# A change to a kernel

A Trainium2 kernel in raw Bass. Each change is traced through the code before it is run; then its result is given, and at the end why.

## The inputs

From the reference program:

~~~python
D_MODEL = 1024
BATCH = 1
SEQ = 256
DEPTH = 2
CHUNK = 64
EPS = 1e-6
HEAD_DIM = 64
ATTN_WIDTH = D_MODEL // 2
ATTN_HEADS = ATTN_WIDTH // HEAD_DIM
ROPE_DIM = HEAD_DIM // 4
ROPE_THETA = 500000.0
IDX_HEADS = 4
IDX_DIM = 64
IDX_SCALE = (IDX_DIM ** -0.5) * (IDX_HEADS ** -0.5)
TOPK_MAX = 256
QBLOCK = 64
CONV_WIDTH = D_MODEL // 2
CONV_GROUPS = 8
CONV_K = 3
N_BRANCH = 2
MLP_HIDDEN = 4 * D_MODEL
PROJ_SIZES = (ATTN_WIDTH, ATTN_WIDTH, ATTN_WIDTH, IDX_HEADS * IDX_DIM, IDX_DIM, IDX_HEADS,
              CONV_WIDTH, CONV_WIDTH, CONV_WIDTH, N_BRANCH * D_MODEL)
IN_COLS = sum(PROJ_SIZES)
DEPTH_2 = 1
N_HEADS_A = 8
N_KV_A = 2
GROUP_A = N_HEADS_A // N_KV_A
N_HEADS_B = 8
WINDOW = 128
WIN_BLOCK = 128
T5_BUCKETS = 32
T5_MAX_DIST = 128
GRID_W = 64
NA_ROWS = 8
NA_COLS = 16
PEER_HEADS = 8
PEER_KEYS = 128
N_EXPERTS = PEER_KEYS * PEER_KEYS
PEER_QDIM = 256
PEER_HALF = PEER_QDIM // 2
PEER_TOPK = 16
PEER_CHUNK = 128
NEG = -1e30
W_QA = N_HEADS_A * HEAD_DIM
def setup_inputs(seed=0):
    out = dict(first_inputs(seed))
    for name, value in second_inputs(seed + 1).items():
        if name != "x":
            out[name + "_2"] = value
    return out
def setup_inputs(seed=0):
    import zlib
    import numpy as np
    out = dict(_drawn_inputs(seed))
    spreads = {}
    factors = {'norm1_g_2': 4.387,
     'sink_a_2': 64.0,
     'out_norm_a_2': 58.667,
     'out_norm_b_2': 51.328,
     'final_g_2': 23.235,
     'norm2_g_2': 13.419}
    for name, (base, spread) in spreads.items():
        noise = np.random.default_rng([zlib.crc32(name.encode()), seed]).standard_normal(out[name].shape)
        drawn = base * np.exp(spread * noise) if base else spread * noise
        out[name] = __import__('jax').numpy.asarray(drawn.astype(out[name].dtype))
    for name, factor in factors.items():
        out[name] = (out[name] * factor).astype(out[name].dtype)
    return out
~~~

## The kernel

This version passes the check below. Parts that the changes do not touch are left out, as marked.

~~~python
import math
import numpy as np
from contextlib import ExitStack
import concourse.bass as bass
from concourse import mybir
F32 = mybir.dt.float32
F32R = mybir.dt.float32r
U32 = mybir.dt.uint32
ALU = mybir.AluOpType
ACT = mybir.ActivationFunctionType
AX = mybir.AxisListType
ENG = mybir.EngineType
P = 128
T, D = 256, 1024
NT, KD = T // P, D // P
LAYERS = 2
H, DH = 8, 64
W = H * DH
KW = W // P
# ... lines 20 to 25 left out
ROPE, ROPE_THETA = DH // 4, 500000.0
# ... lines 27 to 30 left out
PH, PK, PT = 8, 128, 16
# ... lines 32 to 38 left out
PIECE = 1024
RING = 4
# ... lines 41 to 49 left out
FIRST = PH * SEL_PIECES + RING
assert KH - 4 == ADA_PER_LAYER * KD + 4 and KD % ADA_RING == 0
class Line:
    def __init__(self, eng, sem):
        self.eng, self.sem, self.n, self.seen = eng, sem, 0, {}
    def wait(self, *marks):
        for mark in marks:
            if mark is None:
                continue
            sem, value = mark
            if isinstance(value, int):
                if self.seen.get(sem.name, 0) >= value:
                    continue
                self.seen[sem.name] = value
            self.eng.wait_ge(sem, value)
    def done(self, instruction):
        instruction.then_inc(self.sem, 1)
        self.n += 1
        return self.sem, self.n
    def go(self, marks, method, *args, **kw):
        self.wait(*marks)
        return self.done(method(*args, **kw))
    def restart(self):
        self.n, self.seen = 0, {}
def build(nc, stream, x_in, gains2, gain_cols, conv_w, w_ada, b_ada, c_cols, kept_in, rope_in, na_mask_in,
          t5_in, t5_hot, rpb_pad, sinks, sub_keys, gain_out, out):
    ctx = ExitStack()
    with ctx:
        def sb(c, name, shape, dt=F32):
            return c.enter_context(nc.sbuf_tensor(name, shape, dt))
        def sem(name):
            return ctx.enter_context(nc.semaphore(name))
# ... lines 82 to 87 left out
        w_hi = sb(ctx, "w_hi", [P, RING, PIECE], F32R)
        w_lo = sb(ctx, "w_lo", [P, RING, PIECE], F32R)
        u_hi = sb(ctx, "u_hi", [P, KD, T], F32R)
# ... lines 91 to 95 left out
        gains = kept[:, 2 * P + PT:].rearrange("p (g k) -> p g k", g=2 * LAYERS)
        first_gain = gains[:, 0, :]
        st = sb(ctx, "st", [P, 10, NT])
# ... lines 99 to 102 left out
        bank = [ctx.enter_context(nc.psum_tensor(f"bank{i}", [P, 512], F32)) for i in range(8)]
        landed = [sem(f"landed{i}") for i in range(RING)]
        s_hi = sem("s_hi")
        s_split = sem("s_split")
        s_used = sem("s_used")
# ... lines 108 to 111 left out
        s_t5, s_t5w, s_t5b, s_na, s_gain2, s_sink, s_naw, s_sk = (sem(n) for n in (
# ... lines 113 to 124 left out
        s_t5c = sem("s_t5c")
# ... lines 126 to 136 left out
        PE = Line(nc.tensor, sem("s_pe"))
        AC = Line(nc.scalar, sem("s_ac"))
        VE = Line(nc.vector, sem("s_ve"))
        lines = (PE, AC, VE)
        compute = bass.OrderedEngineSet([ENG.PE, ENG.Activation, ENG.DVE])
        V, S, M, G = nc.vector, nc.scalar, nc.tensor, nc.gpsimd
        at = {"piece": 0, "quads": 0}
        bank_marks = [[None, None], [None, None]]
        def dyn(k):
            return at["quads"] * k
        def split_hi(c):
            s = c % RING
            nc.scalar.wait_ge(landed[s], dyn(16) + 16 * (c // RING + 1))
            if c >= RING:
                nc.scalar.wait_ge(s_used, dyn(RING) + (c - RING + 1))
            nc.scalar.activation(w_hi[:, s, :], raw[:, s, :], ACT.Copy).then_inc(s_hi, 1)
        def split_lo(c):
            s = c % RING
            nc.vector.wait_ge(s_hi, dyn(RING) + (c + 1))
            nc.vector.tensor_tensor(w_lo[:, s, :], raw[:, s, :], w_hi[:, s, :].bitcast(F32),
                                    ALU.subtract).then_inc(s_split, 1)
        def split(c):
            split_hi(c)
            split_lo(c)
        def next_piece(last=False):
# ... lines 162 to 165 left out
            nc.tensor.wait_ge(s_split, dyn(RING) + (c + 1))
            return c % RING
        def used(instruction):
            instruction.then_inc(s_used, 1)
            return s_used, dyn(RING) + at["piece"]
        def mm3(o, lh, ll, rh, rl, start, stop):
            M.matmul(o, lh, rh, start=start, stop=False, skip_group_check=True)
            M.matmul(o, lh, rl, start=False, stop=False, skip_group_check=True)
            return M.matmul(o, ll, rh, start=False, stop=stop, skip_group_check=True)
        def piece_b(o, rhs_hi, rhs_lo, kt=KD, parts=1, last=False, ready=None):
            s = next_piece(last)
            for part in range(parts):
                for k in range(kt):
                    if ready is not None:
                        PE.wait(*ready[k])
                    col = (part * kt + k) * P
# ... lines 182 to 184 left out
        def two_pieces(outs, ready):
            slots = [next_piece(), next_piece()]
            n = dyn(RING) + at["piece"]
            for k in range(KD):
                PE.wait(*ready[k])
                w = slice(k * P, (k + 1) * P)
                for o, s in zip(outs, slots):
                    i = mm3(o, w_hi[:, s, w], w_lo[:, s, w], u_hi[:, k, :], u_lo[:, k, :], k == 0, k == KD - 1)
                    if k == KD - 1:
                        i.then_inc(s_used, 1)
            return (s_used, n - 1), (s_used, n)
        def piece_a(o, lhs, ks, width, first, final, banks=()):
            s = next_piece()
            for j, k in enumerate(ks):
                for tt in range(NT):
# ... lines 200 to 202 left out
                    for n in range(width // 512):
                        col = j * width + n * 512
# ... lines 205 to 216 left out
        norm_late, junk_mark, got_sums = [], [None], [None]
        free = {}
        def take(i):
            PE.wait(*free.get(i, ()))
        def keep_clock(b, n):
            for _ in range(n):
                M.matmul(bank[b][:, :], one_r[:, 0:1].to_broadcast([P, P]), one_r[:, 0:1].to_broadcast([P, 512]),
                         start=True, stop=True, skip_group_check=True)
        def transposes(b, sources, marks):
            take(b)
            PE.wait(*marks)
# ... lines 228 to 230 left out
        def split_bank(src, hi, lo, mark, extra=()):
            m = AC.go((mark, *extra), S.activation, hi, src, ACT.Copy)
            return VE.go((m, mark), V.tensor_tensor, lo, src, hi.bitcast(F32), ALU.subtract), m
        def root(ss, n, m, width=1):
            v, minus_half, y, t = (ss[:, j, 0:n] for j in (1, 2, 3, 4))
            guess = ROOT_GUESS + 0.5 * math.log2(width) * 2 ** 23
            m1 = VE.go((m,), V.tensor_scalar, y.bitcast(U32), v.bitcast(U32), -0.5, guess, ALU.mult, ALU.add)
            m = VE.go((m,), V.tensor_scalar, minus_half, v, -0.5 / width, None, ALU.mult)
            VE.wait(m1)
            marks = [m] * n
            for _ in range(3):
                for i in range(n):
                    c = slice(i, i + 1)
                    marks[i] = VE.go((marks[i],), V.scalar_tensor_tensor, t[:, c], y[:, c], minus_half[:, c], y[:, c],
                                     ALU.mult, ALU.mult)
                for i in range(n):
                    c = slice(i, i + 1)
                    marks[i] = VE.go((marks[i],), V.scalar_tensor_tensor, y[:, c], t[:, c], 1.5, y[:, c],
                                     ALU.add, ALU.mult)
            return marks[n - 1]
        def squares(src, junk, row, marks, tt):
            for n in range(2):
                cols = slice(n * 512, (n + 1) * 512)
                m = AC.go((marks[tt][n], junk_mark[0]), S.activation, junk, src[:, tt, cols], ACT.Square,
                          accum_out=st[:, row + n, tt:tt + 1])
                junk_mark[0] = m
            return m
        def token_roots(m):
            m = VE.go((m,), V.scalar_tensor_tensor, st[:, 1, :], st[:, 5, :], D * EPS, st[:, 6, :], ALU.add, ALU.add)
            return root(st, NT, m, D)
        def add_chunk(x, tt, n, scale=None):
            b = 2 * tt + n
            cols = x[:, tt, n * 512:(n + 1) * 512]
            if scale is None:
                m = VE.go((bank_marks[tt][n],), V.tensor_tensor, cols, cols, bank[b][:, :], ALU.add)
            else:
                m = VE.go((bank_marks[tt][n], scale[1]), V.scalar_tensor_tensor, cols, bank[b][:, :],
                          scale[0][:, tt:tt + 1], cols, ALU.mult, ALU.add)
            free[b] = (m,)
            return m
        def held_pieces(count, lhs, acc, steps, whole=False, ahead=True):
# ... lines 272 to 274 left out
            for tt in range(NT):
                for n in range(2):
                    cols = slice(n * 512, (n + 1) * 512)
                    for j in range(count):
                        if tt == n == 0 and j:
                            nc.tensor.wait_ge(s_split, dyn(RING) + (c + j + 1))
# ... lines 281 to 283 left out
                        if tt + n == NT:
                            i.then_inc(s_used, 1)
# ... lines 286 to 288 left out
        def added_and_turned(count, lhs, acc, x, gain, first_bank, scale=None):
            marks, turned, ready = [[None, None], [None, None]], {}, []
            turn_bank = (first_bank, 9 - first_bank, 6, 7, 0, 1, 2, 3)
            def turn(k, tt):
                if tt == 0:
                    take(turn_bank[k])
                PE.wait(marks[tt][k // 4], (s_kept, 16))
                i = M.transpose(bank[turn_bank[k]][:, tt * P:(tt + 1) * P], x[:, tt, k * P:(k + 1) * P], ident)
                if tt == NT - 1:
                    turned[k] = PE.done(i)
            def lower(k):
                src = bank[turn_bank[k]][:, 0:T]
                m1 = AC.go((turned[k],), S.activation, u_hi[:, k, :], src, ACT.Copy, scale=gain[:, k:k + 1])
                m = VE.go((m1, turned[k]), V.scalar_tensor_tensor, u_lo[:, k, :], src, gain[:, k:k + 1],
                          u_hi[:, k, :].bitcast(F32), ALU.mult, ALU.subtract)
                free[turn_bank[k]] = (m1, m)
                ready.append((m1, m))
            def steps():
                marks[0][0] = add_chunk(x, 0, 0, scale)
# ... lines 308 to 317 stand in the diff
            splits = held_pieces(count, lhs, acc, steps())
            for k in range(4):
                turn(k, 1)
            for k in range(4, 7):
                turn(k, 0)
            for k in range(4):
                lower(k)
            for k in range(4, 7):
                turn(k, 1)
            turn(7, 0)
            turn(7, 1)
            for k in range(4, KD):
# ... lines 330 to 337 stand in the diff
            return [[bank[0][:, :], bank[1][:, :]], [bank[2][:, :], bank[3][:, :]]]
        SAME_GROUP = [slice(h, h + 2) for h in range(0, H, 2)]
        SAME_PARITY = [slice(h, h + 3, 2) for h in (0, 1, 4, 5)]
        def attention(tt, nk, q, k, v, bias, bias_mark, buf, o, marks, pairs, sink=None):
            p, pt = buf["p"], buf["pt"]
            mx, nm, sm, ri, es = (buf["rows"][:, j, :] for j in range(5))
            for hp in range(H // 2):
                sbank = buf["score_banks"][hp]
                take(sbank)
                PE.wait(*marks)
                for e, h in enumerate(range(H)[pairs[hp]]):
                    i = M.matmul(bank[sbank][:, e * nk:(e + 1) * nk], q(h), k(h), start=True, stop=True,
                                 skip_group_check=True)
# ... lines 351 to 368 left out
            for h in range(H):
                m1 = AC.go((m,), S.activation, p[:, h, 0:nk], p[:, h, 0:nk], ACT.Exp,
                           bias=nm[:, h:h + 1], accum_out=sm[:, h:h + 1])
# ... lines 372 to 380 left out
            for kt in range(nk // P):
                for g in range(2):
# ... lines 383 to 386 left out
                    src = bank[b][:, :].rearrange("p (h n) -> p h n", h=4)
# ... lines 388 to 397 left out
            PE.wait(*buf["pt_marks"].values())
# ... lines 399 to 420 left out
        xn = sb(ph1, "xn", [P, NT, D])
# ... lines 422 to 429 left out
        gate1 = sb(ph1, "gate1", [P, D])
        gcol = sb(ph1, "gcol", [P, 2, KD])
        acol = sb(ph1, "acol", [P, 4, KD])
# ... lines 433 to 461 left out
        for tt in range(NT):
# ... lines 463 to 467 left out
        def load_piece(i, s):
            nc.sync.wait_ge(s_split, i * RING + (s + 1 - RING))
# ... lines 470 to 476 left out
        hot = buf["p"][0:DH, 0:2, :].rearrange("p a n -> p (a n)")
        t5 = buf["p"][0:DH, 2, 0:H]
        t5_row = buf["p"][0:H, 3:5, :].rearrange("p a n -> p (a n)")
        G.wait_ge(s_x[1], 16)
        G.dma_start(hot, t5_hot).then_inc(s_t5, 16)
        G.dma_start(t5, t5_in).then_inc(s_t5, 16)
# ... lines 483 to 487 left out
        G.wait_ge(s_t5c, 1)
        G.dma_start(t5_dram.rearrange("a (h n) -> (a h) n", h=H), t5_row).then_inc(s_t5w, 16)
        def after_piece(n):
            G.wait_ge(s_used, n)
# ... lines 492 to 511 left out
        def store_ada(g):
# ... lines 513 to 515 left out
            G.dma_start(ada_dram[g:g + 1, :], b_ada[g:g + 1, :], accum_op=ALU.add).then_inc(s_biased, 16)
# ... lines 517 to 525 left out
        x_marks = [[(s_x[tt], 16)] * 2 for tt in range(NT)]
        space_junk = work[:, :, :].rearrange("p a n -> p (a n)")
        ones = VE.go((), V.memset, one[:, :], 1.0)
        ones = VE.go((ones,), V.tensor_copy, one_r[:, :], one[:, :])
        PE.wait(ones)
        keep_clock(4, 20)
# ... lines 532 to 540 stand in the diff
            m = VE.go((m1, i, (s_kept, 16)), V.scalar_tensor_tensor, u_lo[:, k, :], bank[b][:, 0:T],
                      first_gain[:, k:k + 1], u_hi[:, k, :].bitcast(F32), ALU.mult, ALU.subtract)
            free[b] = (m1, m)
            u_ready.append((m1, m))
        for c in range(1, AHEAD):
            split(c)
        for tt in range(NT):
            got_sums[0] = squares(x, space_junk, 5, x_marks, tt)
        for layer in range(LAYERS):
            U = (u_hi, u_lo)
            got = {}
            def main_part():
# ... lines 553 to 585 left out
                for tt in range(NT):
                    mv = AC.go((m, got["rm"]), S.activation, v_sb[:, tt, :], bank[tt][:, :], ACT.Copy,
                               scale=rm[:, 0, tt:tt + 1])
# ... lines 589 to 632 left out
                def sigmoid_part(f, m):
                    got["gate"] = AC.go((m,), S.activation, gate[:, f:f + 2, :], gate[:, f:f + 2, :], ACT.Tanh,
                                        scale=0.5)
# ... lines 636 to 659 left out
            def rope_of(name, dst, f, parts, b):
                n = parts * T
                d = dst[:, :] if name == "ik" else dst[:, f:f + 2, :].rearrange("p a n -> p (a n)")
                PE.wait(got[name, f], (s_rope, 32))
                VE.wait((s_rope, 32))
# ... lines 665 to 674 left out
            def rope_of_ik():
                b = 6
                PE.wait(got["ik", 0], got["iw"], (s_rope, 32))
                VE.wait((s_rope, 32))
# ... lines 679 to 690 left out
            def side_part():
# ... lines 692 to 695 left out
                diag = score[:, 0, :].rearrange("p (t n) -> p t n", t=NT)
                for tt in range(NT):
                    m = VE.go((got["rm"],), V.tensor_scalar, diag[:, tt, :], ident, rm[:, 0, tt:tt + 1],
# ... lines 699 to 702 left out
                take(6)
                PE.wait(m)
                for tt in range(NT):
                    i = M.matmul(bank[6][:, tt * P:(tt + 1) * P], one[:, 0:1].to_broadcast([P, P]),
                                 diag[:, tt, :], start=True, stop=True, skip_group_check=True)
                t = PE.done(i)
                m = VE.go((t,), V.tensor_copy, R, bank[6][:, 0:T])
# ... lines 710 to 721 stand in the diff
                    i = M.transpose(bank[6][:, tt * 32:tt * 32 + 32], ikT[DH:DH + 32, tt * P:(tt + 1) * P],
                                    ident[DH:DH + 32, DH:DH + 32])
                t = got["iw"] = PE.done(i)
                for tt in range(NT):
                    iw_m = VE.go((t, got["rm"]), V.tensor_scalar, iw[:, tt, :],
                                 bank[6][:, tt * 32:tt * 32 + IH], rm[:, 1, tt:tt + 1],
                                 DH ** -0.5 * IH ** -0.5, ALU.mult, ALU.mult)
                free[6] = (iw_m,)
# ... lines 730 to 733 left out
                for tt in range(NT):
                    nk = (tt + 1) * P
                    PE.wait(got["iq", 0, "r"], got["ik", 0, "r"])
                    b = (2, 3)
                    for h in range(IH):
# ... lines 739 to 742 left out
                        i = M.matmul(bank[bb][:, (h // 2) * nk:(h // 2 + 1) * nk],
                                     iqT[r0:r0 + DH, h // 2, tt * P:(tt + 1) * P],
                                     ikT[r0:r0 + DH, 0:nk], start=True, stop=True,
                                     skip_group_check=True)
# ... lines 747 to 749 left out
                    for h in range(IH):
                        src = bank[b[h % 2]][:, (h // 2) * nk:(h // 2 + 1) * nk]
# ... lines 752 to 754 left out
                        if h:
                            m = VE.go((m,), V.tensor_tensor, sc, sc, work[:, 0, 0:nk], ALU.add)
                    free[b[0]] = free[b[1]] = (m,)
                    yield
                    m = VE.go((m,), V.memset, score[0:CHUNK, tt, nk - CHUNK:nk], OUT_OF_BLOCK)
                    src = sc
                    for r in range(TOPK // 8):
                        m = VE.go((m,), V.max, top8[:, :], src)
                        dst = work[:, r % 2, 0:nk]
                        m = VE.go((m,), V.match_replace, dst, top8[:, :], src, TAKEN)
                        src = dst
                        if r % 4 == 3 or tt and r % 2:
                            yield
                    bs = sbias[:, tt, 0:nk]
# ... lines 769 to 774 stand in the diff
                rope_of("k", kT, 2, 2, 6)
                yield
                rope_of("q", qT, 0, 2, 7)
                yield
                rope_of("q", qT, 2, 2, 6)
                yield
                VE.wait((s_t5w, 16))
                ready = [got[n, f, "r"] for n in "qk" for f in (0, 2)] + [got["v"]]
# ... lines 783 to 803 left out
            PE.wait(*got["o"], *got["y"])
            merged, u_marks = [], []
            def split_merged(g):
                src = cc[:, g % 2, :].rearrange("p (a n) -> p a n", a=2)
# ... lines 808 to 813 left out
            for g in range(KD // 2):
# ... lines 815 to 823 left out
                m = VE.go((ma, got["gate"], got.get(("cc", e))), V.scalar_tensor_tensor, cc[:, e, :],
                          g0, 1.0, bank[pb][:, :], ALU.add, ALU.mult)
                free[pb] = (m,)
                m1 = VE.go((mc,), V.scalar_tensor_tensor, rot[:, e, :], g1, 1.0, bank[pc][:, :],
                           ALU.add, ALU.mult)
                free[pc] = (m1,)
                m = VE.go((m, m1), V.tensor_tensor, cc[:, e, :], cc[:, e, :], rot[:, e, :], ALU.add)
                merged.append(m)
                if g:
                    split_merged(g - 1)
            split_merged(KD // 2 - 1)
            acc = acc_banks()
            held = 2
            for k in range(KD - held):
# ... lines 838 to 850 stand in the diff
                if not first:
                    nc.scalar.wait_ge(s_act, (tile - 2) * 3 + 3)
                nc.scalar.activation(relu[:, q, :], bank[4 + q][:, 0:T], ACT.Relu).then_inc(s_relu, 1)
                nc.vector.wait_ge(s_relu, tile + 1)
                nc.vector.tensor_tensor(relu[:, q, :], relu[:, q, :], bank[4 + q][:, 0:T],
                                        ALU.mult).then_inc(s_act, 1)
                nc.vector.wait_ge(s_act, tile * 3 + 1)
                if not first and own is None:
                    nc.vector.wait_ge(s_used, m[1] + 1)
# ... lines 860 to 862 left out
            def down(q, tile, first):
# ... lines 864 to 871 left out
            def ada_piece(g, k):
# ... lines 873 to 880 left out
                else:
                    nc.vector.wait_ge(s_ada, n)
                    nc.vector.scalar_tensor_tensor(total, ada_raw[:, k % ADA_RING, :], c_act[:, k:k + 1], total,
                                                   ALU.mult, ALU.add).then_inc(s_ada, 1)
            def ada_split(g):
# ... lines 886 to 888 left out
                nc.scalar.activation(ada_hi, total, ACT.Copy).then_inc(s_ahi, 1)
                nc.vector.wait_ge(s_ahi, n + 1)
                nc.vector.tensor_tensor(ada_lo, total, ada_hi.bitcast(F32), ALU.subtract).then_inc(s_alo, 1)
            def ada_sum(g):
# ... lines 893 to 895 left out
                for half in range(2):
                    cols = slice(half * 512, (half + 1) * 512)
                    M.matmul(bank[6 + half][:, :], ones, ada_hi[:, cols], start=True, stop=False,
                             skip_group_check=True)
                    i = M.matmul(bank[6 + half][:, :], ones, ada_lo[:, cols], start=False, stop=True,
                                 skip_group_check=True)
                i.then_inc(s_asum, 1)
                nc.scalar.wait_ge(s_asum, n + 1)
                nc.scalar.wait_ge(s_free, n + 1)
                for half in range(2):
                    i = nc.scalar.activation(ada_row[:, half * 512:(half + 1) * 512], bank[6 + half][0:1, :],
                                             ACT.Copy)
                i.then_inc(s_row, 1)
# ... lines 909 to 914 stand in the diff
            up(0, tile0 + 2)
            acc = acc_banks()
            down(0, tile0, True)
            up(1, tile0 + 3)
            take(6), take(7)
# ... lines 920 to 922 left out
            with nc.Fori(0, ADA_PER_LAYER, engines=compute) as g:
                at["quads"], at["piece"] = quads + g * (2 * KD // RING), base
# ... lines 925 to 939 left out
            if layer < LAYERS - 1:
                down(1, tile0 + KH - 3, False)
            nc.tensor.wait_ge(s_act, (tile0 + KH) * 3)
            for b in (4, 5):
                free[b] = ((s_act, (layer + 1) * KH * 3),)
            for b in (6, 7):
                free[b] = ((s_row, (layer + 1) * ADA_PER_LAYER),)
            last_tiles = [(a_hi, a_lo, 1), (o_hi, o_lo, 0), (o_hi, o_lo, 1)]
            if layer < LAYERS - 1:
                last_tiles.pop(0)
            last_downs = (len(last_tiles), lambda j, tt: [a[:, last_tiles[j][2], tt * P:(tt + 1) * P] for a in last_tiles[j][0:2]],
# ... lines 951 to 957 stand in the diff
        mx_hi, mx_lo = sb(ph1b, "mx_hi", [P, KD, T], F32R), sb(ph1b, "mx_lo", [P, KD, T], F32R)
        p2 = sb(ph1b, "p2", [P, H, T])
        bias_a, bias_b = sb(ph1b, "bias_a", [P, H, BIAS_W]), sb(ph1b, "bias_b", [P, H, BIAS_W])
        na_mask = sb(ph1b, "na_mask", [P, GRID_W])
        sink = sb(ph1b, "sink", [P, H])
        ob_sb = sb(ph1b, "ob_sb", [P, NT, W])
        rows2 = sb(ph1b, "rows2", [P, 5, H])
# ... lines 965 to 967 left out
        hT = sb(ph1b, "hT", [P, 4, T])
# ... lines 969 to 979 left out
        def load_column(j, g, done):
            G.dma_start(acol[:, j, :], ada_dram[g:g + 1, :].rearrange("a (k p) -> p (a k)", p=P),
                        allow_slow_non_contiguous=True).then_inc(done, 16)
# ... lines 983 to 1002 left out
        G.dma_start(gate1[:, :], ada_dram[2:3, :].partition_broadcast(P).rearrange(
# ... lines 1004 to 1007 left out
        got = {}
        def column_scale(j, side):
            return VE.go((side, (s_gain2, 32)), V.scalar_tensor_tensor, acol[:, 2 * j + 1, :],
                         acol[:, 2 * j + 1, :], 1.0, gcol[:, j, :], ALU.add, ALU.mult)
        diag = space[:, 3, 0:NT * P].rearrange("p (t n) -> p t n", t=NT)
        def diagonals(r):
            for tt in range(NT):
                m = VE.go((r, (s_kept, 16)), V.tensor_scalar, diag[:, tt, :], ident, st[:, 3, tt:tt + 1], None, ALU.mult)
            return m
        def modulated_to_u(src, marks, scaled, j, on_act):
            ready, late, marks_b = [], [], []
            VE.wait(scaled)
            def lower_tile(k, m, m1):
                ready.append((m1, VE.go((m, m1), V.tensor_tensor, u_lo[:, k, :], hT[:, k % 4, :],
                                        u_hi[:, k, :].bitcast(F32), ALU.subtract)))
            PE.wait(*marks)
            turned = []
            for g, b in enumerate((6, 7, 0, 1)):
                take(b)
                for e in range(2):
                    k = 2 * g + e
                    for tt in range(NT):
                        i = M.matmul(bank[b][:, e * T + tt * P:e * T + (tt + 1) * P], src[:, tt, k * P:(k + 1) * P],
                                     diag[:, tt, :], start=True, stop=True, skip_group_check=True)
                    turned.append(PE.done(i))
            for g, b in enumerate((6, 7, 0, 1)):
                i = turned[2 * g + 1]
                for e in range(2):
                    k = 2 * g + e
                    old = ready[k - 4] if k >= 4 else ()
                    if e == on_act:
                        m = AC.go((i, scaled, *old, *marks_b), S.activation, hT[:, k % 4, :],
                                  bank[b][:, e * T:(e + 1) * T],
                                  ACT.Identity, bias=acol[:, 2 * j, k:k + 1], scale=acol[:, 2 * j + 1, k:k + 1])
                    else:
                        m = VE.go((i, *old, *marks_b), V.tensor_scalar, hT[:, k % 4, :],
                                  bank[b][:, e * T:(e + 1) * T], acol[:, 2 * j + 1, k:k + 1],
                                  acol[:, 2 * j, k:k + 1], ALU.mult, ALU.add)
                    m1 = AC.go((m,), S.activation, u_hi[:, k, :], hT[:, k % 4, :], ACT.Copy)
                    marks_b.append(m)
                    late.append((k, m, m1))
                    if len(late) > 1:
                        lower_tile(*late.pop(0))
                free[b] = tuple(marks_b)
                marks_b.clear()
            lower_tile(*late.pop(0))
            return ready
        space_lo = [space[:, 0, 0:512], space[:, 2, 0:512]]
        scaled = column_scale(0, ada_norm1)
        x_marks, g_marks = [[None, None], [None, None]], [[None, None], [None, None]]
        def sum_of(tt, n):
            cols = slice(n * 512, (n + 1) * 512)
            x_marks[tt][n] = add_chunk(x, tt, n, mlp_scale)
            g_marks[tt][n] = VE.go((x_marks[tt][n], (s_gain2, 32)), V.tensor_tensor, xn[:, tt, cols],
                                   x[:, tt, cols], gains_b[:, 0, cols], ALU.mult)
        def sums():
            for tt in range(NT):
                for n in range(2):
                    sum_of(tt, n)
                    square_of(x, 5, x_marks, tt, n)
# ... lines 1068 to 1070 left out
        def square_of(src, row, marks, tt, n):
            cols = slice(n * 512, (n + 1) * 512)
            junk_mark[0] = AC.go((marks[tt][n], junk_mark[0]), S.activation, space_lo[0], src[:, tt, cols], ACT.Square,
                                 accum_out=st[:, row + n, tt:tt + 1])
            return junk_mark[0]
        splits = held_pieces(*last_downs, sums())
        take(5)
        keep_clock(5, 25)
        m = VE.go((g_marks[1][1],), V.scalar_tensor_tensor, space_lo[1], xn[:, 1, 512:], 1.0, xn[:, 1, 512:],
                  ALU.mult, ALU.mult, accum_out=st[:, 8, 1:2])
        VE.wait(m, junk_mark[0])
        m1 = VE.go((m,), V.tensor_tensor, st[:, 0, :], st[:, 5, :], st[:, 6, :], ALU.add)
        m = VE.go((m,), V.tensor_tensor, st[:, 9, :], st[:, 7, :], st[:, 8, :], ALU.add)
        m1 = VE.go((m1,), V.tensor_scalar, st2[:, 1, :], st[:, 0, :], 1.0 / D, EPS, ALU.mult, ALU.add)
        m = VE.go((m,), V.tensor_scalar, st[:, 4, :], st[:, 9, :], 1.0 / D, None, ALU.mult)
        m = VE.go((m, m1), V.scalar_tensor_tensor, st[:, 1, :], st2[:, 1, :], EPS, st[:, 4, :],
                  ALU.mult, ALU.add)
        m, mean_mark = diagonals(root(st, NT, m)), m1
        split_hi(splits[0]), split_hi(splits[1])
        split_lo(splits[0])
        h_ready = modulated_to_u(xn, (m, *g_marks[0], *g_marks[1]), scaled, 0, 0)
        split_lo(splits[1])
        U = (u_hi, u_lo)
        def own_scale(tt, r):
            got["r1", tt] = VE.go((r, *g_marks[tt]), V.scalar_tensor_tensor, x[:, tt, :], x[:, tt, :],
                                  st2[:, 3, tt:tt + 1], gains_b[:, 0, :], ALU.mult, ALU.mult)
        def masked(n):
            c = BIAS_W // GRID_W
            bb = bias_b[:, 2 * n:2 * n + 2, :].rearrange("p h (q c) -> p (h q) c", c=GRID_W)
            got["bias_b"] = VE.go(((s_na, 16 * (1 + 2 * H)),), V.tensor_tensor, bb, bb,
                                  na_mask[:, :].unsqueeze(1).to_broadcast([P, 2 * c, GRID_W]), ALU.add)
        bufs = [{**buf, "score_banks": (0, 1), "turn_banks": (6, 0)},
                {"p": p2, "pt": xn[:, :, :].rearrange("p t (h n) -> p t h n", h=H), "rows": rows2,
                 "score_banks": (2, 3), "turn_banks": (7, 2)}]
        def unit(tt, kind, q, k, v, bias, bias_mark, o, ready, order, turn_banks, out_bank, limit=None):
# ... lines 1106 to 1108 left out
            for hp, heads in enumerate(order):
                sbank = own["score_banks"][hp % 2]
                take(sbank)
                PE.wait(*(got[name] for name in ready[hp]))
                for e, h in enumerate(range(H)[heads]):
                    i = M.matmul(bank[sbank][:, e * T:(e + 1) * T], q(h), k(h), start=True, stop=True,
                                 skip_group_check=True)
# ... lines 1116 to 1130 left out
            for h in range(H):
                m1 = AC.go((m,), S.activation, p[:, h, :], p[:, h, :], ACT.Exp, bias=nm[:, h:h + 1],
                           accum_out=sm[:, h:h + 1])
# ... lines 1134 to 1142 left out
            marks = []
            for kt in range(NT):
                for g in range(2):
# ... lines 1146 to 1148 left out
                    src = bank[b][:, :].rearrange("p (h n) -> p h n", h=4)
# ... lines 1150 to 1159 left out
            PE.wait(*marks, got[("vat", "vb")[kind]])
# ... lines 1161 to 1172 left out
            got["squares", kind, tt] = AC.go((m,), S.activation, junk[:, tt, :], o, ACT.Square,
                                             accum_out=sst[:, kind, 0, tt:tt + 1])
# ... lines 1175 to 1205 left out
        def turned_va():
            take(7)
            PE.wait(got["va"])
# ... lines 1209 to 1257 left out
        def branch_scales(kind, tiles):
            marks = [got["squares", kind, tt] for tt in range(NT)[tiles]]
# ... lines 1260 to 1264 left out
        def out_part(s, k, tt, n):
            rows, cols = slice(tt * P, (tt + 1) * P), slice(n * 512, (n + 1) * 512)
            return mm3(bank[2 * tt + n][:, :], mx_hi[:, k, rows], mx_lo[:, k, rows], w_hi[:, s, cols], w_lo[:, s, cols],
                       k == 0, k == KD - 1)
        def add_out(tt, n):
            cols = slice(n * 512, (n + 1) * 512)
            b = 2 * tt + n
            m = VE.go((got["out", tt, n], ada_rest, got.get(("hT", n))), V.tensor_tensor, added[:, n, :], bank[b][:, :],
                      gate1[:, cols], ALU.mult)
            free[b] = (m,)
# ... lines 1275 to 1281 stand in the diff
                  10: (a1, a0), 11: (a1, a0), 12: (a1, b0), 13: (a0, a1), 14: (a0, a1, b0), 15: (b1, b0),
                  16: (b1,), 17: (b0, b1)}
        for n, _ in enumerate(main):
            if n == 5:
                turned_va()
            if n < 4:
                masked(n)
            if n == 4:
                r1_mark = root(st2, NT, mean_mark)
# ... lines 1291 to 1299 left out
        for tt in range(NT):
            PE.wait(*got["mixed", 0, tt])
# ... lines 1302 to 1310 left out
        for n in range(2):
            out_part(s, KW - 1, 0, n)
        next(b0)
        next(b1)
        for n in range(2):
            i = out_part(s, KW - 1, 1, n)
        used(i)
        branch_scales(1, slice(0, 1))
        next(b0)
        next(b1)
# ... lines 1321 to 1328 stand in the diff
        PE.wait(*got["mixed", 1, 0])
        for j in range(KW):
            M.wait_ge(s_split, dyn(RING) + (c + j + 1))
            i = out_part(slot[j], KW + j, 0, 0)
        got["out", 0, 0] = PE.done(i)
        add_out(0, 0)
# ... lines 1335 to 1343 stand in the diff
                i = out_part(slot[j], KW + j, 1, n)
            i.then_inc(s_used, 1)
# ... lines 1346 to 1364 stand in the diff
        split_lo(c + KW + 2)
        ph1.close()
        Z = sb(ctx, "Z", [P, PK * T])
        sel = sb(ctx, "sel", [P, 3, T])
        GROUP = 4
        rows_a = sb(ctx, "rows_a", [P, 2, GROUP, P])
        fresh = sb(ctx, "fresh", [P, 2, T])
        rows_b = [a[:, :, :].rearrange("p a (e n) -> p (a e) n", n=P) for a in (a_hi, a_lo)]
# ... lines 1373 to 1389 left out
        AC.wait((s_park, 16))
        VE.wait((s_park, 16))
# ... lines 1392 to 1405 left out
        PE.wait(m, (s_sk, 16))
# ... lines 1407 to 1418 left out
        VE.wait(m)
# ... lines 1420 to 1427 left out
        def top16(rows_of, m):
            m0 = [m] * len(rows_of)
            for r in range(2):
                half = slice(8 * r, 8 * r + 8)
# ... lines 1432 to 1498 left out
        def weigh():
# ... lines 1500 to 1509 left out
            PE.wait(m)
# ... lines 1511 to 1524 left out
        AC.wait(scores_read)
        weave(ups2(), weigh())
        AC.wait(got["sel"])
        VE.wait(got["sel"])
# ... lines 1529 to 1547 left out
        def maps(g):
            q = g % 2
            M.wait_ge(s_eq, 2 * g + 2)
            M.wait_ge(s_hs, g + 1)
            if g >= 2:
                M.wait_ge(s_m, g - 1)
                M.wait_ge(s_kept_g, g - 1)
# ... lines 1555 to 1560 left out
        def keep(g, n):
            S.wait_ge(s_g, g + 1)
            S.activation(by_tile[:, n:PK, tokens(g)], map_of(g, slice(n, PK)), ACT.Copy).then_inc(s_kept_g, 1)
        def apply(g, n):
# ... lines 1565 to 1567 left out
            V.tensor_tensor(zt, zt, map_of(g, slice(0, n)), ALU.mult).then_inc(s_m, 1)
        def up_into_maps(step, tile, kept_groups, new):
            q, cut = tile % 2, T - GROUP * kept_groups
            M.wait_ge(s_z, tile + 1)
# ... lines 1572 to 1591 left out
        for step in range(steps):
            tile, ready = FIRST + step, mapped
# ... lines 1594 to 1613 left out
        M.wait_ge(s_z, PK + 1)
# ... lines 1615 to 1623 left out
        def weighted(q, tile, read, hi=a_hi, lo=a_lo):
            zj = Z[:, bass.ds(tile * T, T)]
            if read is not None:
                S.wait_ge(s_used, read)
            S.activation(hi[:, q, :], zj, ACT.Copy).then_inc(s_ah, 1)
            V.wait_ge(s_ah, tile + 1)
            V.tensor_tensor(lo[:, q, :], zj, hi[:, q, :].bitcast(F32), ALU.subtract).then_inc(s_al, 1)
        def expert_down(q, tile, first=False, last=False):
            weighted(1 - q, tile + 1, dyn(RING) + at["piece"])
            s = next_piece()
            M.wait_ge(s_al, tile + 1)
# ... lines 1635 to 1652 left out
        S.wait_ge(s_used, N_PIECES - PK // 2)
# ... lines 1654 to 1664 left out
        M.wait_ge(s_al, PK)
        VE.wait((s_back, 48))
        marks, done = [[None, None], [None, None]], {}
        spare = Z[:, (2 * NT + 2) * D:(2 * NT + 2) * D + 512]
        def ends():
            for tt in range(NT):
                for n in range(2):
# ... lines 1672 to 1675 left out
                    done["squares"] = AC.go((m, done.get("squares")), S.activation, spare, xr[:, tt, cols], ACT.Square,
                                            accum_out=st[:, 5 + n, tt:tt + 1])
# ... lines 1678 to 1685 left out
        for tt in range(NT):
            for n in range(2):
                cols = slice(n * 512, (n + 1) * 512)
                if n:
                    m1 = AC.go((m, marks[tt][n]), S.activation, yo[:, tt, cols], yo[:, tt, cols], ACT.Copy,
                               scale=st[:, 3, tt:tt + 1])
# ... lines 1692 to 1737 left out
def rope_table():
    half = ROPE // 2
# ... lines 1740 to 1754 left out
def t5_table_of_distance():
    rel = np.arange(T5_W) - (T - 1)
    half, exact = T5_BUCKETS // 2, T5_BUCKETS // 4
# ... lines 1758 to 1762 left out
    hot = np.zeros((DH, T5_W), np.float32)
    inside = n <= WINDOW
    hot[bucket[inside], np.arange(T5_W)[inside]] = 1.0
# ... lines 1766 to 1772 left out
def kernel(**inputs):
# ... lines 1774 to 1776 left out
    t5 = np.zeros((DH, H), np.float32)
# ... lines 1778 to 1809 left out
~~~

## The check

Each version is built for the chip and then run in the instruction-level simulator with its race detector on. The run must end, and the outputs must be finite and agree with the reference within bounds. A version can fail by a data race, a semaphore race, a deadlock, NaN or inf, wrong values, a read of memory that it has not written, or a refusal by the build. The simulator fills memory that was never written with NaN and refuses most reads of bytes that still belong to an earlier tile.

## Change 1, to the kernel above

~~~diff
--- before.py
+++ after.py
@@ -308,10 +308,10 @@
                 yield
                 marks[0][1] = add_chunk(x, 0, 1, scale)
                 squares(x, space_junk, 5, marks, 0)
+                yield
+                marks[1][0] = add_chunk(x, 1, 0, scale)
                 for k in range(4):
                     turn(k, 0)
-                yield
-                marks[1][0] = add_chunk(x, 1, 0, scale)
                 yield
                 marks[1][1] = add_chunk(x, 1, 1, scale)
                 yield
@@ -330,8 +330,7 @@
                 lower(k)
             for c in splits:
                 split(c)
-            got_sums[0] = squares(x, space_junk, 5, marks, 1)
-            return ready
+            return ready, marks
         def acc_banks():
             for b in range(4):
                 take(b)
@@ -532,9 +531,7 @@
         split_hi(0)
         split_lo(0)
         u_ready = []
-        for k, b in enumerate((0, 1, 2, 3, 5, 6, 7, 0)):
-            if k == KD - 1:
-                keep_clock(4, 2)
+        for k, b in enumerate((5, 0, 1, 2, 3, 6, 7, 4)):
             i = transposes(b, [x[:, tt, k * P:(k + 1) * P] for tt in range(NT)], (*x_marks[0], *x_marks[1], (s_kept, 16)))
             m1 = AC.go((i, (s_kept, 16)), S.activation, u_hi[:, k, :], bank[b][:, 0:T], ACT.Copy,
                        scale=first_gain[:, k:k + 1])
@@ -710,12 +707,6 @@
                 got["R"] = VE.go((m,), V.tensor_tensor, R2, R, R, ALU.mult)
                 free[6] = (m,)
                 yield
-                if layer == 0:
-                    take(7)
-                    t = PE.go(((s_t5, 32),), M.matmul, bank[7][0:H, :], t5, hot, start=True, stop=True)
-                    V.wait_ge(*t)
-                    V.tensor_copy(t5_row, bank[7][0:H, :]).then_inc(s_t5c, 1)
-                    free[7] = ((s_t5c, 1),)
                 take(6)
                 PE.wait(got["iwT"])
                 for tt in range(NT):
@@ -769,6 +760,12 @@
                     m = VE.go((m,), V.tensor_tensor, bs, src, sc, ALU.not_equal)
                     m = VE.go((m,), V.tensor_scalar, bs, bs, -1.0, BIG, ALU.add, ALU.mult)
                     got["bias", tt] = m
+                    if tt == layer == 0:
+                        take(7)
+                        t = PE.go(((s_t5, 32),), M.matmul, bank[7][0:H, :], t5, hot, start=True, stop=True)
+                        V.wait_ge(*t)
+                        V.tensor_copy(t5_row, bank[7][0:H, :]).then_inc(s_t5c, 1)
+                        free[7] = ((s_t5c, 1),)
                     yield
                 rope_of("k", kT, 0, 2, 7)
                 yield
@@ -838,13 +835,14 @@
                 PE.wait(*u_marks[k // 2])
                 piece_a(acc, U, (k,), D, k == 0, False)
             PE.wait(*u_marks[-1], *u_marks[-2])
-            u_ready = added_and_turned(
+            u_ready, x_sums = added_and_turned(
                 held, lambda j, tt: [u[:, KD - held + j, tt * P:(tt + 1) * P] for u in U], acc, x,
                 gains[:, LAYERS + layer, :], 4)
-            take(4), take(5)
             def up(q, tile, first=False, own=None):
                 hi, lo = own or (a_hi[:, q, :], a_lo[:, q, :])
-                if not first:
+                if first:
+                    take(4 + q)
+                else:
                     nc.tensor.wait_ge(s_act, (tile - 2) * 3 + 1)
                 m = piece_b([bank[4 + q][:, 0:T]], *U, ready=u_ready if first and q == 0 else None)
                 nc.scalar.wait_ge(*m)
@@ -909,6 +907,7 @@
             tile0 = layer * KH
             up(0, tile0 + 0, True)
             up(1, tile0 + 1, True)
+            got_sums[0] = squares(x, space_junk, 5, x_sums, 1)
             m = token_roots(got_sums[0])
             m = VE.go((m,), V.tensor_tensor, rm[:, 3, :], st[:, 3, :], st[:, 3, :], ALU.mult)
             mlp_scale = (rm[:, 3, :], m)
@@ -951,7 +950,8 @@
                           acc)
             nc.scalar.wait_ge(s_free, (layer + 1) * ADA_PER_LAYER + 1)
             if layer < LAYERS - 1:
-                u_ready = added_and_turned(*last_downs, x, gains[:, layer + 1, :], 5, mlp_scale)
+                u_ready, x_sums = added_and_turned(*last_downs, x, gains[:, layer + 1, :], 5, mlp_scale)
+                got_sums[0] = squares(x, space_junk, 5, x_sums, 1)
                 assert at["piece"] == (layer + 1) * N_LAYER
         ph1a.close()
         ph1b = ph1.enter_context(ExitStack())
@@ -1275,7 +1275,6 @@
             m = VE.go((m, got["r1", tt]), V.tensor_tensor, x[:, tt, cols], x[:, tt, cols], added[:, n, :], ALU.add)
             got["hT", n] = m
             x_marks[tt][n] = m
-            square_of(x, 5, x_marks, tt, n)
         added = hT[:, :, :].rearrange("p (n a) m -> p n (a m)", n=2)
         main, a0, a1, b0, b1 = project(), unit_a(0), unit_a(1), unit_b(0), unit_b(1)
         beside = {3: (a0,), 4: (a1,), 5: (a0,), 6: (a1, a0), 7: (a0, a1), 8: (a1,), 9: (a0,),
@@ -1321,8 +1320,9 @@
         run(b0)
         c = at["piece"]
         slot = [(c + j) % RING for j in range(KW)]
-        split(c + KW - 1)
+        split_hi(c + KW - 1)
         next(b1)
+        split_lo(c + KW - 1)
         scaled = column_scale(1, ada_rest)
         branch_scales(1, slice(1, 2))
         next(b1)
@@ -1335,9 +1335,11 @@
         for j in range(KW):
             if j == KW // 2:
                 run(b1)
+                square_of(x, 5, x_marks, 0, 0)
             i = out_part(slot[j], KW + j, 0, 1)
         got["out", 0, 1] = PE.done(i)
         add_out(0, 1)
+        square_of(x, 5, x_marks, 0, 1)
         PE.wait(*got["mixed", 1, 1])
         for j in range(KW // 2):
             for n in range(2):
@@ -1346,19 +1348,33 @@
         at["piece"] = c + KW
         split_hi(c + KW)
         split_lo(c + KW)
-        for n in range(2):
+        for j in range(KW // 2, KW):
+            i = out_part(slot[j], KW + j, 1, 0)
+        got["out", 1, 0] = PE.done(i)
+        split_hi(c + KW + 1)
+        add_out(1, 0)
+        square_of(x, 5, x_marks, 1, 0)
+        halves = [slice(512 + e * T, 512 + (e + 1) * T) for e in range(2)]
+        for e, cols in enumerate(halves):
             for j in range(KW // 2, KW):
-                i = out_part(slot[j], KW + j, 1, n)
-                if n:
+                k, s = KW + j, slot[j]
+                i = mm3(bank[3][:, e * T:(e + 1) * T], mx_hi[:, k, P:2 * P], mx_lo[:, k, P:2 * P], w_hi[:, s, cols],
+                        w_lo[:, s, cols], False, k == KD - 1)
+                if e:
                     i.then_inc(s_used, 1)
-            got["out", 1, n] = (s_used, dyn(RING) + (c + KW)) if n else PE.done(i)
-            if not n:
-                split_hi(c + KW + 1)
-            add_out(1, n)
+            t = (s_used, dyn(RING) + (c + KW)) if e else PE.done(i)
+            half = added[:, 1, e * T:(e + 1) * T]
+            m = VE.go((t, got["hT", 1]), V.tensor_tensor, half, bank[3][:, e * T:(e + 1) * T], gate1[:, cols], ALU.mult)
+            free[3] = (m,)
+            m = VE.go((m, got["r1", 1]), V.tensor_tensor, x[:, 1, cols], x[:, 1, cols], half, ALU.add)
+            x_marks[1][1] = m
+            junk_mark[0] = AC.go((m, junk_mark[0]), S.activation, space_lo[0][:, 0:T], x[:, 1, cols], ACT.Square,
+                                 accum_out=st[:, 6 + 2 * e, 1:2])
         take(5)
-        keep_clock(5, 20)
+        keep_clock(5, 17)
+        m = VE.go((junk_mark[0],), V.tensor_tensor, st[:, 6, 1:2], st[:, 6, 1:2], st[:, 8, 1:2], ALU.add)
+        m = diagonals(token_roots(m))
         split_lo(c + KW + 1)
-        m = diagonals(token_roots(junk_mark[0]))
         S.dma_start(x_dram.rearrange("t p d -> p t d"), x[:, :, :]).then_inc(s_park, 16)
         split_hi(c + KW + 2)
         h2_ready = modulated_to_u(x, (m, *x_marks[0], *x_marks[1]), scaled, 1, 1)
~~~

### Trace

1. The hunks, in the diff's order.
- (a) `steps()`: the four `turn(k, 0)` move behind `marks[1][0] = add_chunk(x, 1, 0, scale)`; banks 2 and `turn_bank[0:4]`.
- (b) `added_and_turned` drops the tile-1 `squares` and returns `ready, marks`.
- (c) The first transposes use banks (5, 0, 1, 2, 3, 6, 7, 4); `keep_clock(4, 2)` goes.
- (d, e) The t5 matmul and copy (bank 7, `t5`, `hot`, `t5_row`, `s_t5`, `s_t5c`) move into the `tt` loop, at `tt == layer == 0`.
- (f) `take(4), take(5)` become `take(4 + q)` in `up` when `first`.
- (g, h) The tile-1 `squares` is called after the two first `up`, and right after the second `added_and_turned`; `st` rows 5 and 6.
- (i, k) `square_of` leaves `add_out` and is called explicitly for (0,0) and (0,1).
- (j) `split(c + KW - 1)` becomes `split_hi`, `next(b1)`, `split_lo`; `s_hi`, `s_split`.
- (l) The (1,1) output chunk is cut into two halves of 256 columns in bank 3, with matmuls, VectorE reads, squares into `st[:, 6]` and `st[:, 8]`, and a summing add; `keep_clock(5, 17)`; `split_lo(c + KW + 1)` moves behind the roots.

2. Hunk (a). Do the moved transposes have their data and a free bank? `turn(k, 0)` for k = 0..3 waits `marks[0][0]`, set in the first stage. With `first_bank` 4 the banks are 4, 5, 6, 7; with 5 they are 5, 4, 6, 7. None is an accumulator bank 0..3, and `take(turn_bank[k])` stays inside `turn`. Only the position in the PE queue changes.

3. Hunks (b, g, h). Is `got_sums[0]` still complete before `token_roots`? `squares` waits `marks[1][n]` and `junk_mark[0]`, writes `st[:, 5, 1]` and `st[:, 6, 1]`, and `token_roots(got_sums[0])` follows on the next line. The junk chain puts the tile-0 squares before it. In (h) the call sits where the removed one ended the function, so the ScalarE sequence is the same. In (g) it now follows two `Relu` activations that wait on PE; PE waits there on `u_ready`, issued earlier. No cycle forms.

4. Hunk (c). Bank 4 receives the k = 7 transposes after 20 `keep_clock` matmuls, both on PE. The Trainium skill, "TensorE: Matmul & The Clock Gate", states that matmuls start and end in program order. All eight banks are now distinct, and each gets `free[b] = (m1, m)`. Closed by that line.

5. Hunks (d, e). `take(7)` and `free[7] = ((s_t5c, 1),)` travel with the block, which still runs once (layer 0, tt 0). `rope_of("k", kT, 0, 2, 7)` comes later; whether it takes bank 7 is in left-out lines. `hot` and `t5_row` alias `buf["p"]`, and `VE.wait((s_t5w, 16))` still follows the loop before the attention. `s_t5w` needs `s_t5c` to reach 1, which the copy gives earlier in the VectorE queue. The GpSimd work behind `G.wait_ge(s_t5c, 1)` is mostly left out.

6. Hunk (f). `free[4]` and `free[5]` hold the marks of `lower(0)` and `lower(1)`. `up(0, tile0, True)` takes bank 4 before writing it, `up(1, tile0 + 1, True)` takes bank 5. Each write is behind its own wait.

7. Hunk (j). `split_lo` waits `s_hi` at `dyn(RING) + (c + 1)` and increments `s_split` once. No other split is visible between the two halves, so the counts keep their order; the body behind `next(b1)` is left out.

8. Hunks (i, k). `square_of(x, 5, x_marks, 0, 0)` runs at j = 2, after `add_out(0, 0)` has set `x_marks[0][0]`. (0,1) follows `add_out(0, 1)`, and (1,0) follows `add_out(1, 0)`. Three of four sums are written as before; the fourth is treated in step 11.

9. Hunk (l), counts. KW = 512 / 128 = 4, T = 256. The loop `range(KW // 2)` increments `s_used` twice (j = 0, 1). The e = 1 pass increments it for j = 2 and 3, so the total reaches `c + 4`, matching `t`. Slots 2 and 3 are released only by the e = 1 matmuls, the last readers. `start` is False and was False before, since `k == 0` does not hold for k = 6, 7; the sums accumulate on set bits. Shapes: output [128, 256], weights `cols` 512:768 and 768:1024 of a 1024 piece, `added[:, 1, ...]` of width 512. All are in range.

10. Hunk (l), bank 3 by hand. Trip e = 0: PE issues six matmuls into `bank[3][:, 0:256]`, and the last gives `t = PE.done(i)`. VectorE waits `t` and `got["hT", 1]`, then reads `bank[3][:, 0:256]` on all 128 partitions; `free[3] = (m,)`. Trip e = 1: PE issues six matmuls into `bank[3][:, 256:512]`, all four quadrants. Does anything hold these writes until the read of trip 0 ends? The loop calls `mm3` directly, with no `take(3)` and no `PE.wait`, and `mm3` contains no wait. The next PE wait is `take(5)`, after the loop and for another bank. In the other direction, the read waits only for the e = 0 matmuls. So the e = 1 writes start as the mark fires, the same event that releases the read. The Trainium skill, "PSUM — Partial Sum Buffer", states that two engines on one bank and quadrant collide even on disjoint columns, and that guards go by bank, not by address. The passing code read bank 3 once, after `s_used` reached `c + KW`. The PE write and the VectorE read of bank 3 are unordered in the printed lines.

11. Hunk (l), sums. Trip 0 accumulates into `st[:, 6, 1:2]`, trip 1 into `st[:, 8, 1:2]`, chained by `junk_mark[0]`. The add waits the last mark and folds row 8 into row 6; `token_roots(m)` waits that add and reads rows 5 and 6. Row 8 was last read by the phase's early `st[:, 9, :]` sum, and the new write waits a much later VectorE mark. The halves of `added` are disjoint and both wait `got["hT", 1]`, from `add_out(0, 1)`. `x_marks[1][1]` ends as the trip-1 mark. The values come out right if bank 3 is read cleanly.

12. The parking `S.dma_start` of `x` shows no wait of its own. ScalarE has already waited the mark of the last `x` add in the trip-1 square, which precedes the DMA in its queue. That wait orders it after the last write to `x`. `split_lo(c + KW + 1)` waits an `s_hi` increment issued earlier on ScalarE, so its move blocks nothing.

13. Weighing. Steps 2 to 9, 11 and 12 close on printed lines, apart from the left-out GpSimd and rope code of step 5, which shows no fault. Step 10 does not close: PE writes columns 256:512 of bank 3 while VectorE reads columns 0:256, with no semaphore between them on any schedule. The new operands are legal for their engines, so the build should accept the kernel. The forecast is a PSUM bank conflict on bank 3, reported as a data race.

Verdict before the run: it fails with a data race (chance of passing: 10 in 100).

### Result

The version failed with a data race.

~~~text
PsumBankConflict: PSUM bank conflict (core 0): DVE READ(bank3) and the earlier PE WRITE(bank3) both use PSUM bank 3, partitions 0-31, and nothing orders them: the earlier instruction is PE instruction #5844 and engine DVE is only synchronized with PE instructions through #5838.
Prior Instruction I-9222 :  PE Matmult out=[dt.float32@bank3_set+256:[[512, 128], [1, 256]]] in=[dt.float32r@w_hi_set+3840:[[4096, 128], [1, 256]], dt.float32r@mx_lo_set+1920:[[2048, 128], [1, 128]]] start_tensor_calc=False stop_tensor_calc=True tile_size=(128, 128) tile_position=(0, 0)  update:S[s_used]++1
Current Instruction I-9211 : DVE TensorTensor wait:S[s_pe]>=154 out=[dt.float32@hT_set+512:[[1024, 128], [1, 256]]] in=[dt.float32@bank3_set:[[512, 128], [1, 256]], dt.float32@gate1_set+512:[[1024, 128], [1, 256]]] op=AluOpType.mult  update:S[s_ve]++1
~~~

## Trying a fix

Step 10 found this: the DVE read I-9211 waits only s_pe 154, reached at PE #5838, while I-9222 is #5844, the last of trip 1's six matmuls. Both partial sums already live in bank 3, so trip 1 must wait for trip 0's read through `free[3]`.

~~~diff
--- before.py
+++ after.py
@@ -1357,4 +1357,6 @@
         halves = [slice(512 + e * T, 512 + (e + 1) * T) for e in range(2)]
         for e, cols in enumerate(halves):
+            if e:
+                take(3)
             for j in range(KW // 2, KW):
                 k, s = KW + j, slot[j]
~~~

`take(3)` in trip 1 waits the mark of the trip-0 multiply, the only reader of the first half, so bank 3 passes from PE to VectorE and back in order. That multiply needs nothing from the trip-1 matmuls: the splits before it need only `s_used` up to c + 2. No cycle is visible and no count changes. The remaining risk is a later fault that this one hid, such as one around the moved `split_lo`. Chance of passing: 90 in 100.

The patched version passed the check.

The pass confirms that `take(3)` cures the fault without a deadlock; no chip ran it. It gives up the overlap of the trip-1 matmuls with the trip-0 read; the add into `x` and the square may still run beside them. "trip 1 must wait for trip 0's read" is too strong: the read could instead wait for trip 1's matmuls. No other printed place shows the slip, and no hunk was tested alone.

## Why change 1 failed

The deciding rule is in the Trainium skill, "PSUM — Partial Sum Buffer": PSUM is guarded by bank and quadrant, not by address. Before the change, this (1,1) sum in bank 3 was read once, behind `(s_used, dyn(RING) + (c + KW))`, which its last matmul raises. By that page a chip is harmed wherever the two accesses overlap in time: status 1004 and mostly wrong data for the reader (not run).

The trace in hindsight. Step 10 decided it, by the real cause.

Steps 5 and 7 rested on left-out lines (`rope_of`, the GpSimd work, the body behind `next(b1)`). The patched version keeps the moved t5 block and the separated `split_hi` and `split_lo`, so its run settles both steps for the simulator alone. Step 13 excepted only step 5 from closing on printed lines, which is false: step 7 also rested on a left-out body. Step 11's "last read" of row 8 covers printed lines only; the patched version also keeps the half sums, and its run bears them out together with the other hunks. Step 12 cited no skill page for ordering the parking DMA behind ScalarE's earlier wait; the patched version has the same arrangement, and the chip case is not run.

To carry over. When a change splits one PSUM bank into column halves so that VectorE or ScalarE reads the first half early, check that the matmuls into the second half wait for that read, or that the read waits for them. Disjoint columns of one bank and quadrant do not separate two engines.
